# A change to a kernel

A Trainium2 kernel in raw Bass. Each change is traced through the code before it is run; then its result is given, and at the end why.

## The inputs

From the reference program:

~~~python
D_MODEL = 1024
BATCH = 1
SEQ = 1024
DEPTH = 1
DEC_BATCH = 8
DEC_SEQ = 4
PAST_LEN = 1024
PAGE_SIZE = 128
MIX_WIDTH = D_MODEL
GLA_WIDTH = MIX_WIDTH // 2
GLA_HEADS = 4
GLA_DV = GLA_WIDTH // GLA_HEADS
GLA_DK = GLA_DV // 2
GLA_KEY = GLA_HEADS * GLA_DK
GLA_GATE_RANK = 16
GLA_GATE_TAU = 16.0
GLA_CHUNK = 64
DSA_WIDTH = MIX_WIDTH - GLA_WIDTH
DSA_HEADS = 8
DSA_HEAD_DIM = DSA_WIDTH // DSA_HEADS
DSA_KV_HEADS = 2
DSA_KV_WIDTH = DSA_KV_HEADS * DSA_HEAD_DIM
IDX_HEADS = 4
IDX_DIM = 64
TOPK_MAX = 256
Q_BLOCK = 128
N_GROUPS = 4
EXPERTS_PER_GROUP = 4
N_EXPERTS = N_GROUPS * EXPERTS_PER_GROUP
TOP_K_IN_GROUP = 2
D_EXPERT = 256
EPS = 1e-6
IN_SIZES = (GLA_KEY, GLA_KEY, GLA_WIDTH, GLA_GATE_RANK, GLA_WIDTH,
            DSA_WIDTH, DSA_KV_WIDTH, DSA_KV_WIDTH, IDX_HEADS * IDX_DIM, IDX_DIM, IDX_HEADS)
IN_TOTAL = sum(IN_SIZES)
kernel_name = "hymba_gla_dsa_hmoe_adaln_step"
_gather_rows = jax.vmap(lambda a, i: a[i])
~~~

The reference program's inputs, by name, type and shape:

~~~text
x_prompt: float32 [1, 1024, 1024]
x_sample: float32 [8, 4, 1024]
cache_k: float32 [1, 80, 128, 2, 64]
cache_v: float32 [1, 80, 128, 2, 64]
cache_idx_k: float32 [1, 80, 128, 64]
state_gla: float32 [1, 8, 4, 64, 128]
page_table: int32 [8, 8]
c_prompt: float32 [1, 1024]
c_sample: float32 [8, 1024]
w_ada: float32 [1, 1024, 6144]
b_ada: float32 [1, 6144]
norm1_g: float32 [1, 1024]
w_in: float32 [1, 1024, 2644]
w_gla_gate2: float32 [1, 16, 256]
b_gla_gate: float32 [1, 256]
gla_norm_g: float32 [1, 128]
w_out: float32 [1, 1024, 1024]
norm2_g: float32 [1, 1024]
w_route_group: float32 [1, 1024, 4]
b_route_group: float32 [1, 4]
w_route_expert: float32 [1, 1024, 16]
b_route_expert: float32 [1, 16]
w_exp_gate: float32 [1, 16, 1024, 256]
w_exp_up: float32 [1, 16, 1024, 256]
w_exp_down: float32 [1, 16, 256, 1024]
final_norm_g: float32 [1024]
~~~

## The kernel

This version passes the check below. Parts that the changes do not touch are left out, as marked.

~~~python
from contextlib import ExitStack
import numpy as np
import concourse.bass as bass
from concourse import mybir
F32 = mybir.dt.float32
F16 = mybir.dt.float16
BF16 = mybir.dt.bfloat16
U16 = mybir.dt.uint16
I32 = mybir.dt.int32
ALU = mybir.AluOpType
ACT = mybir.ActivationFunctionType
AX = mybir.AxisListType
P = 128
# ... lines 14 to 18 left out
NS = NSEQ * DT
NT = SEQ // P
TILES = NT + 1
TOK = SEQ + NS
PAGES = 8
PAST = PAGES * P
LS = PAST + NS
# ... lines 26 to 31 left out
HD = 64
# ... lines 33 to 40 left out
assert BLOCKS == 4 * STREAM
# ... lines 42 to 49 left out
HIGH_BITS, LOW_BITS = 15, 16
# ... lines 51 to 56 left out
def constants():
# ... lines 58 to 61 left out
    parts = {
# ... lines 63 to 79 left out
        "low_bits": np.broadcast_to([2.0 ** (LOW_BITS - 1 - i) for i in range(LOW_BITS)], (P, LOW_BITS)),
# ... lines 81 to 83 left out
    place, at = {}, 0
# ... lines 85 to 88 left out
    bits = np.broadcast_to(np.array([1 << (30 - i) for i in range(HIGH_BITS)] + [BLK - 1, -BLK], np.int32), (P, HIGH_BITS + 2))
    return np.ascontiguousarray(table), place, np.ascontiguousarray(bits)
def projections():
    jobs = [("tm_dsa", i, 0) for i in range(TILES)]
    jobs += [("iq", m, c) for m in range(2) for c in range(2)]
    jobs += [("iq_samp", 0, 0)]
    first = len(jobs)
    jobs += [("glr", 0, c) for c in range(3)]
    jobs += [("gate", m, c) for m in range(2) for c in range(3)]
    jobs += [("gqk_part", 0, 0)] + [("gqk", m, c) for m in range(4) for c in range(3)]
    jobs += [("gv", 0, 0), ("gv_part", 0, 0)] + [("gv", i, 0) for i in range(1, TILES)]
    second = len(jobs)
    for i in range(TILES):
        jobs += [("gr", i, 0)] + [("dq", i - GQ, 0)] * (GQ <= i < 2 * GQ) + [("gr_part", 0, 0)] * (i == NT - 1)
    third = len(jobs)
    jobs += [("dq_part", 0, 0), ("dq", 0, 1)]
    jobs += [("dq", m, 2) for m in range(4)]
    jobs += [("dq", m, 1) for m in range(1, 4)]
    return jobs, first, second, third
INDEX_JOBS = [(i, s0, min(512, P * (i + 1) - s0)) for i in range(TOPK // P, NT) for s0 in range(0, P * (i + 1), 512)]
class Own:
    def __init__(self, engine, sem):
        self.engine, self.sem, self.n = engine, sem, 0
    def did(self, instruction):
        instruction.then_inc(self.sem, 1)
        self.n += 1
        return self.n
    def wait(self, n=None):
        self.engine.wait_ge(self.sem, self.n if n is None else n)
def hybrid_decoder_step(nc, place, a, a_out):
    jobs, first_gla, first_gr, first_dq = projections()
    n_jobs = len(jobs)
    job_of = {j: n for n, j in enumerate(jobs)}
    first_gqk = job_of["gqk_part", 0, 0]
    n_gqk = job_of["gv", 0, 0] - first_gqk
# ... lines 124 to 126 left out
    with ExitStack() as ctx:
        def sb(name, shape, dt=F32):
            return ctx.enter_context(nc.sbuf_tensor(name, shape, dt))
        def sem(name):
            return ctx.enter_context(nc.semaphore(name))
        def sems(name, n):
            return [sem(f"{name}{i}") for i in range(n)]
        n_const = sum(w for _, w in place.values())
        const = sb("const", [P, n_const])
# ... lines 136 to 138 left out
        bits = sb("bits", [P, HIGH_BITS + 2], I32)
        pages = sb("pages", [1, NSEQ * PAGES], I32)
        c_t = sb("c_t", [P, KT, QUAD])
        w_glr = sb("w_glr", [P, KT, QUAD])
        b_gate = sb("b_gate", [P, 2])
        gla_g = sb("gla_g", [P, 1])
        ss = sb("ss", [P, TILES])
        rstd = sb("rstd", [P, TILES])
        norm1_t = sb("norm1_t", [P, KT])
        shift1_t = sb("shift1_t", [P, KT, 1 + NSEQ])
        gain1_t = sb("gain1_t", [P, KT, 1 + NSEQ])
        iw = sb("iw", [P, TILES, GQ])
        ik_twice = sb("ik_twice", [P, 2, 2, HD])
        marks = sb("marks", [P, 2, LS], U16)
        REP, HT, W, KS, G = 0, 7168, 15616, 23808, 38208
        END = G + 10944
        mem = sb("mem", [P, END])
        def at(offset, *shape, r=P):
            n = int(np.prod(shape))
            assert offset + n <= END
            v = mem[0:r, offset:offset + n]
            if len(shape) == 1:
                return v
            names = "abcd"[:len(shape)]
            return v.rearrange(f"p ({' '.join(names)}) -> p {' '.join(names)}",
                               **{names[i]: shape[i] for i in range(1, len(shape))})
# ... lines 165 to 167 left out
        ada_m1 = at(KS + 6004, ADA_C)
# ... lines 169 to 172 left out
        dkv = at(KS, TILES, 256)
        dk_t = at(KS + 2304, TOK)
        ik_t = at(KS + 3360, TOK)
        iq_t = at(KS + 4416, 2, TOK)
        ik_rows = at(KS + 6528, TILES, HD)
        glr_t = at(KS + 7104, TOK)
        w_g2 = at(KS + 8160, 256)
        samp_part = at(KS + 7616, GW)
        out_part = at(G + 7168, 2, GW)
        MASK = KS + 8416
        mask_at = [MASK + P * (i * (i + 1) // 2) for i in range(TILES)]
        score = [at(mask_at[i], P * (i + 1)) for i in range(NT)] + [at(mask_at[NT], LS)]
        assert mask_at[NT] + LS <= G
        width_before = {i: sum(P * (k + 1) for k in range(2, i)) for i in range(2, TILES)}
        n_halves = width_before[NT] + LS
        assert KS + 3360 + n_halves // 2 <= KS + 6528
        halves = mem[:, KS + 3360:KS + 3360 + n_halves // 2].bitcast(U16)
        relu_out = at(G, GQ, 512)
        ik_seq_t = at(G + 2048, 2, PAST)
        relu_samp = at(G + 4096, 2, LS)
# ... lines 193 to 255 left out
        s_out_a = sem("s_stored_keys")
# ... lines 257 to 260 left out
        s_top = sem("s_topk_steps")
# ... lines 262 to 265 left out
        inter_rows = at(KS + 7104, 2, 2 * DV)
# ... lines 267 to 273 left out
        p_samp = at(G + 4224, 2, LS)
        dq_samp = at(REP + 6848, NSEQ, 32)
        attn_samp = at(REP, GQ * NS, r=NS)
        far_pages = at(KS + 3360, RING, PAGES, P)
        p_samp_t = at(REP + 2048, 2, PAGES + 1, P)
        GROUP_BLOCKS = NT + 1
        prob = [at(G + 4224, GQ, GROUP_BLOCKS * P), at(KS + 3360, GQ, GROUP_BLOCKS * P)]
# ... lines 281 to 289 left out
        assert KS <= X1
# ... lines 291 to 333 left out
        assert X_SLOT + 2 * D <= G
        slot_i = sb("slot_i", [P, 2 * TILES], I32)
        expert_i = sb("expert_i", [1, 2, STEPS], I32)
        is_new_i = sb("is_new_i", [1, 2, STEPS], I32)
# ... lines 338 to 341 left out
        ids_i = sb("ids_i", [P, STEPS], I32)
# ... lines 343 to 352 left out
        assert 2 * TILES * D <= X1
# ... lines 354 to 356 left out
        y_sq = at(G + 3584, D)
        top_t = sb("top_t", [P, 7], I32)
        top_try = sb("top_try", [P, 7], I32)
        top_keep = sb("top_keep", [P, 7], I32)
        top_keep_f = sb("top_keep_f", [P, 7])
        top_low = sb("top_low", [P, 7])
        top_try_low = sb("top_try_low", [P, 7])
        top_count = sb("top_count", [P, 7])
# ... lines 365 to 370 stand in the diff
        a_sum = sb("a_sum", [P, NT, 8])
        a_inv = at(G + 10368, 2 * NT * GQ)
# ... lines 373 to 378 stand in the diff
        s_o_samp = sem("s_o_samp")
        s_w_out_loaded = sem("s_w_out_loaded")
        s_o_samp_kept = sem("s_o_samp_kept")
        s_w_route_loaded = sem("s_w_route_loaded")
        s_x1 = sem("s_x1")
        s_experts_known = sem("s_experts_known")
        s_h2_turned = sem("s_h2_turned")
        s_h2 = sem("s_h2")
# ... lines 387 to 469 left out
        turns = [(k, slot, b) for k, (pair, n) in enumerate(groups) for slot in range(2) for b in range(pair[slot] + 1)]
        assert len(turns) == GROUP_BLOCKS * len(groups)
        def unit_of(u):
            k, slot, g, n = units[u]
            (hi, lo), half = groups[k]
            at_c = 0 if slot == 0 else P * (hi + 1)
            i = (hi, lo)[slot]
            return i, 2 * half + g, n, prob[k % 2][:, 2 * n + g, at_c:at_c + P * (i + 1)]
# ... lines 478 to 484 stand in the diff
        w_ada = a["w_ada"][0].rearrange("(k p) c -> k p c", p=P)
        w_in = a["w_in"][0].rearrange("(k p) c -> p k c", p=P)
        def find_pages(engine, b):
            return [engine.value_load(pages[0:1, b * PAGES + p:b * PAGES + p + 1], min_val=0, max_val=a["cache_k"].shape[1] - 1)
                    for p in range(PAGES)]
        def load_pages(engine, b, found, name, to, loaded):
            cache = a[name][0]
            for p, page in enumerate(found[b]):
                rows_of_page = cache[bass.ds(page, 1)]
                rows_of_page = rows_of_page.rearrange("a p d -> (a p) d" if len(rows_of_page.shape) == 3 else "a p n d -> (a p) (n d)")
                engine.dma_start(to[b][:, p, :] if to is ik_pages else to[:, b % RING, p, :], rows_of_page).then_inc(loaded[b % RING], 16)
        @block.sync
        def _(sp):
# ... lines 498 to 543 left out
            for n in range(2):
                sp.dma_start(state_in[:, :, n, :], a["state_gla"][0, :, 2 * n:2 * n + 2, :, :].rearrange("b a k v -> (a k) b v")).then_inc(s_st_in, 16)
            sp.wait_ge(s_proj, first_gr)
            for n in range(2):
                for g in range(GQ):
                    sp.dma_start(w_slot[1][:, :, (2 * g + n) * HD:(2 * g + n + 1) * HD],
                                 w_in[:, :, C_DQ + (GQ * n + g) * HD:C_DQ + (GQ * n + g + 1) * HD]).then_inc(s_w[1], 16)
            sp.wait_ge(s_proj, job_of["gr", NT, 0] + 1)
# ... lines 552 to 557 stand in the diff
            for b in (b for b in range(NSEQ) if b % RING < RING - 1):
                sp.wait_ge(s_k_pages_turned, b + 1)
                if b < RING:
                    load_pages(nc.sync, b, found, "cache_v", near_pages, s_kp)
                else:
                    load_pages(nc.sync, b, found, "cache_v", far_pages, s_far)
            sp.wait_ge(s_v_pages_used, 2)
            sp.dma_start(w_out[:, 0:4, :], a["w_out"][0, 0:GW, :].rearrange("(k p) c -> p k c", p=P)).then_inc(s_w_out_loaded, 16)
# ... lines 566 to 580 left out
            def load_gate_up(j, half, e, needed):
                for n, name in enumerate(("w_exp_gate", "w_exp_up")):
# ... lines 583 to 622 left out
        def _(pool):
# ... lines 624 to 643 left out
            pool.sem_inc(s_iw_spread, 1)
            key_rows = lambda t: a_out[t].rearrange("o s g p n d -> (o s g p) (n d)").rearrange("(g p) c -> p g c", p=P)
            pool.dma_start(key_rows("k_prompt"), dkv[:, 0:NT, 0:P]).then_inc(s_out_a, 16)
            pool.dma_start(key_rows("v_prompt"), dkv[:, 0:NT, P:2 * P]).then_inc(s_out_a, 16)
            pool.dma_start(a_out["idx_k_prompt"].rearrange("o s g p d -> (o s g p) d").rearrange("(g p) c -> p g c", p=P),
                           ik_rows[:, 0:NT, :]).then_inc(s_out_a, 16)
            pool.dma_start(a_out["k_sample"].rearrange("o b t n d -> (o b t) (n d)"), dkv[0:NS, NT, 0:P]).then_inc(s_out_a, 16)
            pool.dma_start(a_out["v_sample"].rearrange("o b t n d -> (o b t) (n d)"), dkv[0:NS, NT, P:2 * P]).then_inc(s_out_a, 16)
            pool.dma_start(a_out["idx_k_sample"].rearrange("o b t d -> (o b t) d"), ik_rows[0:NS, NT, :]).then_inc(s_out_a, 16)
# ... lines 653 to 661 left out
            pool.sem_inc(s_pool_prepared, 1)
# ... lines 663 to 679 left out
                                          K("seq_row", NS)[:, b:b + 1], None, ALU.mult)
            last.then_inc(s_own_rows, 1)
            pool.wait_ge(s_state, NT)
            for j in range(2):
                pool.dma_start(a_out["gla_state_prompt"][0, 0, 2 * j:2 * j + 2].rearrange("a k v -> (a k) v"), state[:, j, :]).then_inc(s_states_out, 16)
            pool.wait_ge(s_state_samp, 1)
            for j in range(2):
                pool.dma_start(a_out["gla_state_sample"][0, :, 2 * j:2 * j + 2].rearrange("b a k v -> (a k) b v"), state_in[:, :, j, :]).then_inc(s_states_out, 16)
# ... lines 688 to 693 stand in the diff
            pool.wait_ge(s_evac, job_of["dq", 3, 2] + 1)
            own.did(pool.memset(dq_samp[:, :], 0.0))
            own.wait()
            for n in range(2):
                for g in range(GQ):
                    head = (n * GQ + g) * DT
                    last = pool.tensor_copy(dq_samp[n * HD:(n + 1) * HD, :, head:head + DT],
# ... lines 701 to 744 left out
            for i in range(TILES):
                r = rows(i)
                for n, y in enumerate((y_a, y_b)):
                    at_pair = slot_i[0:r, n * TILES + i:n * TILES + i + 1]
                    pool.indirect_dma_start(y[0:r, i, :], None, y_of_slot, bass.IndirectOffsetOnAxis(at_pair, axis=0)).then_inc(s_yp[(i + 1) // 2], 16)
            pool.wait_ge(s_out_a, 16 * 6)
            pool.wait_ge(s_states_out, 64)
        @block.tensor
        def _(pe):
# ... lines 754 to 787 left out
            def project(n):
                kind, i, c = jobs[n]
# ... lines 790 to 816 left out
                elif kind in ("tm_dsa", "gv", "gr"):
                    parts = {"tm_dsa": [(w_dsa, 0, 256, 0), (w_dsa, C_IK - C_DKV, HD + GQ, 256)],
                             "gv": [(w_slot[1], 0, 512, 0)], "gr": [(w_slot[0], 0, 512, 0)]}[kind]
                    for w, c0, width, to in parts:
                        for k in range(KT):
                            mm = pe.matmul(bank[0:rows(i), to:to + width], h_t[:, k, cols(i)], w[:, k, c0:c0 + width],
# ... lines 823 to 866 left out
            def index_job(job):
                i, s0, width = INDEX_JOBS[job]
                for h in range(GQ):
# ... lines 870 to 873 left out
                    pe.matmul(psum[:, 4 + h, 0:width], iq_t[half, h // 2, cols(i)], ik_t[half, s0:s0 + width],
# ... lines 875 to 924 left out
            for c, (t0, n_t) in enumerate(TOKEN_CHUNKS):
# ... lines 926 to 930 left out
            for n in range(first_gla, first_gqk):
                project(n)
            for j in range(n_gqk):
                project(first_gqk + j)
                for n_pass, k in slices[j * len(slices) // n_gqk:(j + 1) * len(slices) // n_gqk]:
                    ada_products(ada_ring1, n_pass, k)
            for n in range(first_gqk + n_gqk, first_gr):
# ... lines 938 to 1067 left out
            for half in range(2):
# ... lines 1069 to 1073 left out
                pe.matmul(psum[:, half, 0:NS], visible, score[NT][0:NS, PAST:LS], start=False, stop=True).then_inc(s_samp_scores, 1)
            for half in range(2):
# ... lines 1076 to 1078 left out
                t = pe.transpose(psum[0:NS, 2 + half, 0:P], p_samp[:, half, PAST:LS], ident)
                t.then_inc(s_p_samp_turned, 1)
            def score_pair(u):
                i, g, _, _ = unit_of(u)
                _, slot, second, _ = units[u]
# ... lines 1084 to 1138 left out
            for m, (k, slot, b) in enumerate(turns):
# ... lines 1140 to 1267 left out
        def _(act):
            own = Own(act, s_own_act)
            copy = ACT.Copy
# ... lines 1271 to 1274 left out
            act.activation(norm1_t[:, :], c_turned[:, :, 1 + NSEQ], copy)
            act.wait_ge(s_ss, 1)
            act.activation(c_t[:, :, 0:1 + NSEQ], c_turned[:, :, 0:1 + NSEQ], copy).then_inc(s_ct, 1)
            def keep_ada(n_pass, m):
# ... lines 1279 to 1281 left out
                act.activation(m, psum[:, (2, 2, 3)[n_pass], :], copy).then_inc(s_ada_m, 1)
            act.wait_ge(s_const, 48)
            act.wait_ge(s_ss, 2)
            for g in range(TILES // 3):
                act.wait_ge(s_x[g], 48)
                own.wait()
                for i in range(3 * g, 3 * g + 3):
                    own.did(act.activation(x_sq[0:rows(i), i % 3, :], x_in[i][0:rows(i), :], ACT.Square, accum_out=ss[0:rows(i), i:i + 1]))
                own.wait()
                at_g = slice(3 * g, 3 * g + 3)
                own.did(act.activation(rstd[:, at_g], ss[:, at_g], ACT.Ln, scale=1.0 / D, bias=K("eps")))
                own.wait()
                act.activation(rstd[:, at_g], rstd[:, at_g], ACT.Exp, scale=-0.5).then_inc(s_rstd, 1)
# ... lines 1295 to 1297 left out
            for k in range(MOD_DVE, KT):
                last = act.activation(h_t[:, k, 0:SEQ], h_t[:, k, 0:SEQ], ACT.Identity, scale=gain1_t[:, k, 0:1], bias=shift1_t[:, k, 0:1])
            last.then_inc(s_h_t, 1)
            def keep(n):
                kind, i, c = jobs[n]
# ... lines 1303 to 1306 left out
                if kind == "tm_dsa":
                    if i >= 2:
                        act.wait_ge(s_k_tp, i - 1)
                    act.activation(dkv[0:r, i, :], bank[0:r, 0:256], copy)
                    act.activation(ik_rows[0:r, i, :], bank[0:r, 256:256 + HD], copy)
                    act.activation(iw[0:r, i, :], bank[0:r, 256 + HD:256 + HD + GQ], copy, scale=GQ ** -0.5)
                    k = act.activation(ik_twice[0:r, i % 2, :, :], bank[0:r, 256:256 + HD].unsqueeze(1).to_broadcast([r, 2, HD]), copy)
                elif kind == "iq":
                    k = act.activation(iq_t[:, i, t0:t0 + n_t], bank[:, 0:n_t], copy)
                elif kind == "iq_samp":
                    k = act.activation(iq_twice, bank[0:NS, 0:GQ * HD].rearrange("p (h d) -> p h d", h=GQ).unsqueeze(2).to_broadcast([NS, GQ, 2, HD]), copy)
                elif kind == "gqk":
                    if i < 2:
                        k = act.activation(gq_t[:, i, t0:t0 + n_t], bank[:, 0:n_t], copy, scale=DK ** -0.5)
                    else:
                        k = act.activation(gk_t[:, i - 2, t0:t0 + n_t], bank[:, 0:n_t], copy)
                elif kind == "glr":
                    k = act.activation(glr_t[:, t0:t0 + n_t], bank[:, 0:n_t], copy)
                elif kind.endswith("_part"):
                    k = act.activation(samp_part, bank, copy)
                elif kind == "gate":
                    k = act.activation(b_t[:, i, t0:t0 + n_t], bank[:, 0:n_t], ACT.Identity, bias=b_gate[:, i:i + 1])
                elif kind == "gv":
                    k = act.activation(gv[0:r, i, :], bank[0:r, :], copy)
# ... lines 1331 to 1334 left out
                elif kind == "dq":
                    k = act.activation(dq_t[:, i, t0:t0 + n_t], bank[:, 0:n_t], copy, scale=-(HD ** -0.5))
                k.then_inc(s_evac, 1)
            def keep_keys(i):
                act.wait_ge(s_k_tp, i + 1)
                r = rows(i)
                act.activation(dk_t[:, cols(i)], psum[:, 2 + i % 2, 0:r], copy)
                act.activation(ik_t[:, cols(i)], psum[:, 2 + i % 2, P:P + r], copy).then_inc(s_k_t, 1)
# ... lines 1343 to 1349 left out
            def relu_job(job):
                i, s0, width = INDEX_JOBS[job]
                for h in range(GQ):
# ... lines 1353 to 1356 left out
                    act.activation(relu_out[:, h, 0:width], psum[:, 4 + h, 0:width], ACT.Relu, scale=HD ** -0.5).then_inc(s_relu, 1)
            def keep_queries():
                act.wait_ge(s_ixs, IQ_TURNED)
                act.activation(iw_set, psum[:, 3, 0:2 * NS].rearrange("p (s t) -> p s t", s=2), copy)
                for h in range(GQ):
                    kept = act.activation(iq_own[:, :, h * DT:(h + 1) * DT], psum[:, 2, h * NS:(h + 1) * NS].rearrange("p (b t) -> p b t", b=NSEQ), copy)
                kept.then_inc(s_ixs_relu, 1)
            def relu_own():
                act.wait_ge(s_ixs, OWN_LOGITS)
                act.activation(relu_samp[:, :, PAST:LS], psum[:, 3, 2 * NS:4 * NS].rearrange("p (s t) -> p s t", s=2), ACT.Relu,
                               scale=HD ** -0.5).then_inc(s_ixs_relu, 1)
            def keep_ik(pair):
                if pair == 2:
                    act.wait_ge(s_ixs, SET_LOGITS)
                for c in range(2):
                    act.wait_ge(s_ikp_used, 2 * pair + c + 1)
                    act.activation(ik_seq_t[:, pair % 2, c * 512:(c + 1) * 512], psum[:, 2 + c, :], copy).then_inc(s_iks_t, 1)
            def relu_set(of_set):
                act.wait_ge(s_ixs, SET_LOGITS + of_set)
                act.activation(relu_samp[:, of_set, 0:PAST].rearrange("p (c n) -> p c n", c=2), psum[:, 0:2, :], ACT.Relu,
                               scale=HD ** -0.5).then_inc(s_ixs_relu, 1)
            sample_steps = [keep_queries, relu_own, lambda: keep_ik(0), lambda: keep_ik(1), lambda: relu_set(0),
                            lambda: keep_ik(2), lambda: keep_ik(3), lambda: relu_set(1)]
            for job in range(len(INDEX_JOBS)):
                relu_job(job)
                if job < len(sample_steps):
# ... lines 1383 to 1388 stand in the diff
            n = own.did(act.activation(tmp_t, b_t, ACT.Abs))
            own.wait(n)
            n = own.did(act.activation(tmp_t, tmp_t, ACT.Exp, scale=-1.0))
            own.wait(n)
# ... lines 1393 to 1398 stand in the diff
            act.activation(e_last, sums[:, :, :, P - 1], ACT.Exp, scale=1 / TAU)
            act.activation(e_seq, tmp_t[:, :, SEQ + DT - 1:TOK:DT], ACT.Exp, scale=1 / TAU)
# ... lines 1401 to 1406 stand in the diff
            own.wait(n)
            act.sem_inc(s_gate_act, 1)
# ... lines 1409 to 1417 stand in the diff
                own.wait(squared[i])
                act.activation(rstd_g[0:r, i, :], ss_g[0:r, i, :], ACT.Sqrt, scale=1.0 / DV, bias=K("eps", r)).then_inc(s_rstd_g, 1)
            for c in range(TILES):
                r = rows(c)
                act.wait_ge(s_gla_k_turned, c + 1)
                if c >= 2:
                    act.wait_ge(s_kv, c - 1)
                act.activation(k_rows[0:r, c % 2, :, :], psum[0:r, 4, 0:2 * P].rearrange("p (j k) -> p j k", j=2), copy).then_inc(s_gla_k_kept, 1)
# ... lines 1426 to 1430 left out
                if c == NT:
                    act.wait_ge(s_inter, 1)
                    act.activation(inter_rows.rearrange("p s v -> p (s v)"), psum[:, 3, :], copy).then_inc(s_inter_kept, 1)
                act.wait_ge(s_o, c + 1)
                act.wait_ge(s_kv, c + 1)
                if c >= 1:
                    own.wait(squared[-1])
                for h in range(H_GLA):
                    n = own.did(act.activation(squares[0:r, h * DV:(h + 1) * DV], psum[0:r, 5 + c % 2, h * DV:(h + 1) * DV], ACT.Square, accum_out=ss_g[0:r, c, h:h + 1]))
                squared.append(n)
# ... lines 1441 to 1447 stand in the diff
            act.wait_ge(s_proj, n_jobs)
            for b in range(NSEQ):
                act.wait_ge(s_k_pages_turned, b + 1)
                if b >= SET:
                    act.wait_ge(s_k_seq_used, 1)
                turned = psum[:, 0:2, :] if b % 2 else psum[:, 2:4, :]
                act.activation(k_seq_t[:, b % SET, :].rearrange("p (c n) -> p c n", c=2), turned, copy).then_inc(s_k_seq_t, 1)
            def keep_mix_g(i):
                r = rows(i)
                act.wait_ge(s_mix_g_turned, i + 1)
                act.activation(mix_t[:, 0:4, cols(i)], psum[:, 2 + i % 2, 0:4 * r].rearrange("p (k t) -> p k t", k=4), copy,
                               scale=gla_g[:, 0:1]).then_inc(s_mix_g_t, 1)
# ... lines 1460 to 1462 left out
            for half in range(2):
                act.wait_ge(s_samp_min, half + 1)
                act.activation(p_samp[:, half, 0:PAST].rearrange("p (c s) -> p c s", c=2), psum[:, 4 + 2 * half:6 + 2 * half, :], ACT.Exp,
                               scale=-1.0, bias=p_min[:, half:half + 1], accum_out=p_sum[:, 2 * half:2 * half + 1])
                act.activation(p_samp[:, half, PAST:LS], psum[:, half, 0:NS], ACT.Exp,
                               scale=-1.0, bias=p_min[:, half:half + 1], accum_out=p_sum[:, 2 * half + 1:2 * half + 2]).then_inc(s_p_samp_exp, 1)
            act.wait_ge(s_states_out, 64)
            act.wait_ge(s_mix_g, TILES)
            for half in range(2):
                act.wait_ge(s_p_samp_turned, half + 1)
                act.activation(p_samp_t[:, half, 0:PAGES, :].rearrange("p (c k) r -> p c (k r)", c=2), psum[:, 4 + 2 * half:6 + 2 * half, :], copy)
                act.activation(p_samp_t[0:NS, half, PAGES, :], psum[0:NS, 2 + half, 0:P], copy).then_inc(s_p_samp_t, 1)
            act.wait_ge(s_p_inv, 1)
            for half in range(2):
                act.wait_ge(s_o_samp, half + 1)
                act.activation(o_samp[:, half, :], psum[:, 4 + 2 * half, 0:P], copy, scale=p_sum[:, 2 * half:2 * half + 1]).then_inc(s_o_samp_rows, 1)
            for half in range(2):
                act.wait_ge(s_v_pages_used, half + 1)
                for n in range(2):
                    of_head = psum[n * HD:(n + 1) * HD, 5 + 2 * half, 0:P].rearrange("p (b n g t) -> p n g b t", b=SET, n=2, g=GQ)[:, n]
                    at_tokens = slice(SEQ + half * SET * DT, SEQ + (half + 1) * SET * DT)
                    for g in range(GQ):
                        kept = act.activation(mix_t[n * HD:(n + 1) * HD, 4 + g, at_tokens].rearrange("p (b t) -> p b t", t=DT), of_head[:, g], copy)
            kept.then_inc(s_o_samp_kept, 1)
            def exponent(u):
# ... lines 1488 to 1490 left out
                act.activation(x, x, ACT.Exp, scale=-1.0, bias=a_min[:, i, head:head + 1],
                               accum_out=a_sum[:, i, head:head + 1]).then_inc(s_exp, 1)
            def keep_turned(m):
# ... lines 1494 to 1496 left out
                act.activation(prob_t[:, m % 3, :], psum[:, 4 + m % 2, :], copy).then_inc(s_turn_kept, 1)
            def keep_o(k, slot):
                pair, half = groups[k]
                act.wait_ge(s_weighed, GROUP_BLOCKS * k + (pair[0] + 1 if slot == 0 else GROUP_BLOCKS))
                act.activation(mix_t[:, 4 + 2 * half:6 + 2 * half, cols(pair[slot])],
                               psum[:, 6 + slot, 0:2 * P].rearrange("p (g t) -> p g t", g=2), copy).then_inc(s_o_prompt, 1)
            KEPT_AFTER = 2
            o_after = {GROUP_BLOCKS * k + (pair[0] if slot == 0 else GROUP_BLOCKS - 1) + KEPT_AFTER: (k, slot)
                       for k, (pair, n) in enumerate(groups) for slot in range(2)}
            for u in range(PER_GROUP):
                exponent(u)
            for m, (k, slot, b) in enumerate(turns):
                step = m % GROUP_BLOCKS
                keep_turned(m)
                if m == len(turns) - 5:
                    act.wait_ge(s_out_part, 1)
                    act.activation(out_part, psum[:, 2:4, :], copy).then_inc(s_out_part_kept, 1)
# ... lines 1514 to 1520 left out
            def square2(i):
                r = rows(i)
                act.wait_ge(s_x1, i + 1)
                n = own.did(act.activation(h2_sq[0:r, :], x1[0:r, i, :], ACT.Square, accum_out=ss[0:r, i:i + 1]))
                own.wait(n)
                act.activation(rstd[0:r, i:i + 1], ss[0:r, i:i + 1], ACT.Sqrt, scale=1.0 / D, bias=K("eps", r)).then_inc(s_rstd2, 1)
            def keep_h2(i):
# ... lines 1528 to 1531 left out
                act.activation(h2_t[:, i % 2, :, 0:r].rearrange("p (c k) t -> p c k t", c=2),
                               psum[:, 4:6, 0:4 * r].rearrange("p c (k t) -> p c k t", k=4), copy).then_inc(s_h2_t, 1)
            def keep_logits(i):
                r = rows(i)
                act.wait_ge(s_logits, i + 1)
                act.activation(logit[0:r, i, :], psum[0:r, 6, 0:20], copy).then_inc(s_logits_kept, 1)
# ... lines 1538 to 1548 left out
            act.activation(ids_i[:, :], psum[:, 2, 0:STEPS], copy).then_inc(s_ids_known, 1)
            def keep_x(j):
# ... lines 1551 to 1553 left out
                act.activation(x_slot_t[:, j % 2, :, :].rearrange("p (c k) t -> p c (k t)", c=2), psum[:, 0:2, :], copy).then_inc(s_x_slot_t, 1)
            keep_x(0)
            for j in range(STEPS):
# ... lines 1557 to 1563 left out
                if j == 0:
                    act.wait_ge(s_ids_turned, 2)
                    act.activation(weight_of.rearrange("p n j -> p (n j)"), psum[:, 5, 0:2 * STEPS], copy).then_inc(s_ids_known, 1)
# ... lines 1567 to 1569 left out
                act.activation(hid_t[:, u, :, :], psum[:, 4 + u, 0:2 * P].rearrange("p (m t) -> p m t", m=2), copy).then_inc(s_hid_t, 1)
            for i in range(TILES):
                r = rows(i)
                act.wait_ge(s_y_sum, i + 1)
                n = own.did(act.activation(y_sq[0:r, :], x1[0:r, i, :], ACT.Square, accum_out=y_ss[0:r, i:i + 1]))
                own.wait(n)
                act.activation(y_rstd[0:r, i:i + 1], y_ss[0:r, i:i + 1], ACT.Sqrt, scale=1.0 / D, bias=K("eps", r)).then_inc(s_y_rstd, 1)
        @block.vector
        def _(dve):
# ... lines 1579 to 1604 left out
            dve.sem_inc(s_mod1, 1)
# ... lines 1606 to 1614 left out
            for job, (i, s0, width) in enumerate(INDEX_JOBS):
                to = score[i][:, s0:s0 + width]
                for h in range(GQ):
# ... lines 1618 to 1620 left out
                    x, w = relu_out[:, h, 0:width], iw[:, i, h:h + 1]
                    if h == 0:
                        k = dve.tensor_scalar(to, x, w, None, ALU.mult)
                    else:
                        k = dve.scalar_tensor_tensor(to, x, w, to, ALU.mult, ALU.add)
                    k.then_inc(s_ix_sum, 1)
                    n += 1
                if s0 + width == P * (i + 1):
                    dve.wait_ge(s_ix_sum, n)
# ... lines 1630 to 1635 stand in the diff
                    i, r, width = rowsets[j]
                    if step >= 2:
                        own.wait(start + step - 1)
                    own.did(dve.tensor_scalar(marks[0:r, j % 2, 0:width].bitcast(F16), score[i][0:r, 0:width], cuts[j], None,
                                              compare, ALU.add, accum_out=top_count[0:r, j:j + 1]))
            def choose_sign(sets):
                some = slice(sets[0], sets[-1] + 1)
                own.wait()
                count_above([0.0] * n_sets, ALU.is_ge, sets)
                own.wait()
                own.did(dve.tensor_scalar(top_sign[:, some], top_count[:, some], float(TOPK), None, ALU.is_ge))
                own.wait()
                for j in sets:
                    width = rowsets[j][2]
                    own.did(dve.tensor_scalar(top_want[:, j:j + 1], top_sign[:, j:j + 1], float(TOPK - (width - TOPK + 1)),
                                              float(width - TOPK + 1), ALU.mult, ALU.add))
# ... lines 1652 to 1654 left out
                for j in sets:
                    i, r, width = rowsets[j]
                    own.did(dve.tensor_scalar(score[i][0:r, 0:width], score[i][0:r, 0:width], top_sign[0:r, j:j + 1], None, ALU.mult))
            own.did(dve.memset(top_count[:, :], 0.0))
            own.did(dve.memset(top_t[:, :], 0))
            dve.wait_ge(s_score, NT - 2)
            choose_sign(range(n_sets - 1))
            dve.wait_ge(s_ixs_sum, 1)
            own.did(dve.tensor_copy(score[NT][0:NS, 0:512], psum[0:NS, 4, :]))
            own.did(dve.tensor_copy(score[NT][0:NS, 512:PAST], psum[0:NS, 5, :]))
            dve.tensor_tensor(score[NT][0:NS, PAST:LS], psum[0:NS, 7, 0:NS], K("samp_hidden", NS), ALU.subtract).then_inc(s_score, 1)
            dve.wait_ge(s_score, NT - 2 + 1)
            choose_sign(range(n_sets - 1, n_sets))
            own.wait()
            high = [halves[0:r, width_before[i]:width_before[i] + width].bitcast(BF16) for i, r, width in rowsets]
            low = [halves[0:r, width_before[i]:width_before[i] + width] for i, r, width in rowsets]
            for j, (i, r, width) in enumerate(rowsets):
# ... lines 1672 to 1683 stand in the diff
                    dve.wait_ge(s_top, bit * steps + 1)
# ... lines 1685 to 1697 stand in the diff
                dve.wait_ge(s_pool_prepared, 1)
                n = own.did(dve.scalar_tensor_tensor(b_t.rearrange("p j t -> p (j t)"), b_t.rearrange("p j t -> p (j t)"), 0.0,
                                                     tmp_t.rearrange("p j t -> p (j t)"), ALU.min, ALU.subtract))
                own.wait(n)
                for j in range(2):
                    n = own.did(dve.tensor_tensor_scan(tmp_t[:, j, :], reset16[:, :], b_t[:, j, :], 0.0, ALU.mult, ALU.add))
                own.wait(n)
                sums = tmp_t[:, :, 0:SEQ].rearrange("p j (c t) -> p j c t", t=P)
# ... lines 1706 to 1710 left out
                n = own.did(dve.tensor_copy(b_t[:, :, SEQ:TOK], tmp_t[:, :, SEQ:TOK]))
                own.wait(n)
                dve.wait_ge(s_gate_act, GATE_ENDS)
                dve.sem_inc(s_gate_dve, 1)
            BITS_BEFORE_GATES = 3
            seek_high(0, BITS_BEFORE_GATES)
            centre_gates()
# ... lines 1718 to 1723 stand in the diff
                if j >= 2:
                    own.wait(joined[j - 2])
                else:
                    joined = []
                own.did(dve.scalar_tensor_tensor(mark, high[j], cut, own_low, ALU.is_equal, ALU.mult))
                own.wait()
# ... lines 1730 to 1739 stand in the diff
                    low_bit = K("low_bits")[:, bass.ds(bit, 1)].to_broadcast([P, n_sets])
                    at_0 = bit * low_steps + base
                    dve.wait_ge(s_top, at_0)
# ... lines 1743 to 1753 stand in the diff
            dve.tensor_tensor(gq_t, gq_t, tmp_t, ALU.mult).then_inc(s_gate_dve, 1)
            dve.wait_ge(s_gate_act, EXP_K)
            dve.tensor_tensor(gk_t, gk_t, b_t, ALU.mult).then_inc(s_gate_dve, 1)
            dve.wait_ge(s_pool_prepared, 2)
            def mix_gla(i):
                r = rows(i)
                o = gv[0:r, i, :].rearrange("p (h v) -> p h v", h=H_GLA)
# ... lines 1761 to 1768 left out
            for c in range(TILES):
# ... lines 1770 to 1784 left out
                if c < NT:
                    seek_low(c * LOW_BITS // NT, (c + 1) * LOW_BITS // NT)
# ... lines 1787 to 1794 left out
                else:
                    mix_gla(c - 1)
                    dve.wait_ge(s_o, TILES)
                    for q, bank in enumerate((2, 3, 4, 7)):
                        s2 = state_in[:, 2 * q:2 * q + 2, :, :].rearrange("p b j v -> p (b j v)")
                        n = own.did(dve.tensor_tensor(s2, s2, psum[:, bank, :], ALU.add))
                    own.wait(n)
                    for j in range(2):
                        s2 = dve.tensor_tensor(state_in[:, :, j, :], state_in[:, :, j, :], e_seq[:, j, :].unsqueeze(2).to_broadcast([P, NSEQ, DV]), ALU.mult)
                    s2.then_inc(s_state_samp, 1)
# ... lines 1805 to 1810 stand in the diff
            own.did(dve.tensor_scalar(top_keep_f[:, :], top_t[:, :].bitcast(F32), 2.0 ** -126, None, ALU.is_ge))
            own.wait()
            own.did(dve.tensor_tensor(top_cut[:, :], top_t[:, :].bitcast(F32), top_keep_f[:, :], ALU.mult))
            own.wait()
            own.did(dve.tensor_tensor(top_cut[:, :], top_cut[:, :], top_sign[:, :], ALU.mult))
            for j, (i, r, width) in enumerate(rowsets):
                own.did(dve.tensor_scalar(score[i][0:r, 0:width], score[i][0:r, 0:width], top_sign[0:r, j:j + 1], None, ALU.mult))
            own.wait()
            count_above([top_cut[0:r, j:j + 1] for j, (i, r, width) in enumerate(rowsets)], ALU.is_gt)
            own.wait()
            own.did(dve.tensor_scalar(top_want[:, :], top_count[:, :], -1.0, float(TOPK), ALU.mult, ALU.add))
            for j, (i, r, width) in enumerate(rowsets):
                x, cut = score[i][0:r, 0:width], top_cut[0:r, j:j + 1]
                mark, run = marks[0:r, 0, 0:width].bitcast(F16), marks[0:r, 1, 0:width].bitcast(F16)
# ... lines 1825 to 1830 left out
                own.did(dve.scalar_tensor_tensor(mark, run, top_want[0:r, j:j + 1], mark, ALU.is_le, ALU.mult))
# ... lines 1832 to 1846 left out
            def mask_and_min(u):
                i, g, n, x = unit_of(u)
                k = units[u][0]
                width = P * (i + 1)
# ... lines 1851 to 1856 left out
                banks = psum[:, score_bank(u):score_bank(u) + (width + 511) // 512, :].rearrange("p c s -> p (c s)")[:, 0:width]
# ... lines 1858 to 1876 left out
            dve.wait_ge(s_out_a, 16 * 6)
# ... lines 1878 to 1883 left out
            def gate_add(i):
# ... lines 1885 to 1889 left out
                dve.sem_inc(s_x1_summed, 1)
# ... lines 1891 to 1912 left out
            def over(x, *shape):
                for _ in range(len(shape) + 1 - len(x.shape)):
# ... lines 1915 to 1939 left out
            dve.sem_inc(s_groups_centred, 1)
            dve.wait_ge(s_ranks, 1)
            step(dve.tensor_scalar(blocks_i, psum[:, 1, 0:NE], float(BLK - 1), None, ALU.add))
            step(dve.tensor_tensor(blocks_i, blocks_i, bits[:, HIGH_BITS + 1:HIGH_BITS + 2].to_broadcast([P, NE]), ALU.bitwise_and))
# ... lines 1944 to 1946 left out
            dve.tensor_scalar(ended[0:BLOCKS, :], blocks_end[0:BLOCKS, :], K("block_col", BLOCKS)[:, 0:1], None,
                              ALU.is_le, ALU.add, accum_out=expert_col[0:BLOCKS, :]).then_inc(s_routed, 1)
# ... lines 1949 to 1954 left out
            step(dve.tensor_tensor(pair_low_i, pair_low_i, bits[:, HIGH_BITS:HIGH_BITS + 1].to_broadcast([P, 2 * TILES]), ALU.bitwise_and))
# ... lines 1956 to 1965 left out
            dve.sem_inc(s_slots_marked, 1)
            dve.wait_ge(s_ranks, 3)
            blocks = expert_f.rearrange("p h j -> p (h j)")
            step(dve.tensor_scalar(blocks[0:1, :], psum[0:1, 3, 0:BLOCKS], float(NE - 1), None, ALU.min))
# ... lines 1970 to 1972 left out
            dve.sem_inc(s_experts_known, 1)
# ... lines 1974 to 1981 left out
            dve.sem_inc(s_slots_marked, 1)
            step(dve.tensor_scalar(row_of_slot, pair_block, float(BLK * STREAM), None, ALU.is_ge))
            for n in (2, 3):
                step(dve.scalar_tensor_tensor(row_of_slot, pair_block, float(n * BLK * STREAM), row_of_slot, ALU.is_ge, ALU.add))
            step(dve.scalar_tensor_tensor(row_of_slot, row_of_slot, float(BLK - 4 * BLK * STREAM), pair_low, ALU.mult, ALU.add))
# ... lines 1987 to 2052 left out
~~~

## The check

Each version is built for the chip and then run in the instruction-level simulator with its race detector on. The run must end, and the outputs must be finite and agree with the reference within bounds. A version can fail by a data race, a semaphore race, a deadlock, NaN or inf, wrong values, a read of memory that it has not written, or a refusal by the build. The simulator fills memory that was never written with NaN and refuses most reads of bytes that still belong to an earlier tile.

## Change 1, to the kernel above

~~~diff
--- before.py
+++ after.py
@@ -365,6 +365,11 @@
         top_want = sb("top_want", [P, 7])
         top_sign = sb("top_sign", [P, 7])
         top_cut = sb("top_cut", [P, 7])
+        samp_shift = sb("samp_shift", [NS, 1])
+        samp_signs = sb("samp_signs", [NS, 1])
+        samp_keep = sb("samp_keep", [NS, 1])
+        samp_bound = sb("samp_bound", [NS, 1])
+        samp_found = sb("samp_found", [NS, 1])
         p_min = sb("p_min", [P, 4])
         p_sum = sb("p_sum", [P, 4])
         a_min = sb("a_min", [P, NT, 8])
@@ -373,6 +378,8 @@
         y_ss = at(G + 10816, TILES)
         y_rstd = at(G + 10832, TILES)
         s_k_pages_turned = sem("s_k_pages_turned")
+        s_samp_key = sem("s_samp_key")
+        s_samp_found = sem("s_samp_found")
         s_mix_g_t = sem("s_mix_g_t")
         s_v_pages_used = sem("s_v_pages_used")
         s_p_samp_turned = sem("s_p_samp_turned")
@@ -478,7 +485,7 @@
         def score_bank(u):
             k, slot, g, n = units[u]
             return 2 * n + (g if slot == 1 else 0)
-        TOP_STEPS = HIGH_BITS * (TILES - 2 + 5) + 1 + LOW_BITS * (TILES - 2 + 4)
+        TOP_STEPS = HIGH_BITS * (NT - 2 + 5) + 1 + LOW_BITS * (NT - 2 + 4)
         block = ctx.enter_context(nc.Block())
         rows_of = lambda ap: ap.rearrange("a b d -> (a b) d")
         x_dram = lambda i: a["x_prompt"][0, i * P:(i + 1) * P, :] if i < NT else rows_of(a["x_sample"])
@@ -552,6 +559,7 @@
             for b in range(RING - 1):
                 load_pages(nc.sync, b, found, "cache_k", near_pages, s_kp)
             sp.wait_ge(s_top, TOP_STEPS)
+            sp.wait_ge(s_samp_found, 2)
             sp.wait_ge(s_ada_stored[1], 64)
             for b in range(RING, NSEQ - 1):
                 load_pages(nc.sync, b, found, "cache_k", far_pages, s_far)
@@ -688,6 +696,7 @@
             pool.wait_ge(s_proj, job_of["gr", NT, 0] + 1)
             load_pages(nc.gpsimd, RING - 1, found, "cache_k", near_pages, s_kp)
             pool.wait_ge(s_top, TOP_STEPS)
+            pool.wait_ge(s_samp_found, 2)
             pool.wait_ge(s_out_a, 16 * 6)
             pool.wait_ge(s_ada_stored[1], 64)
             load_pages(nc.gpsimd, NSEQ - 1, found, "cache_k", far_pages, s_far)
@@ -1383,6 +1392,26 @@
                     sample_steps[job]()
             act.wait_ge(s_ix_sum, GQ * len(INDEX_JOBS))
             first_gv = job_of["gv", 0, 0]
+            samp_at = sum(P * (i + 1) for i in range(2, NT))
+            samp_halves = halves[0:NS, samp_at:samp_at + LS]
+            samp_keys = (samp_halves.bitcast(mybir.dt.int16), samp_halves)
+            samp_marks = at(KS + 6528, LS // 2, r=NS).bitcast(BF16)
+            def samp_bit(phase, i):
+                n_bits = (HIGH_BITS, LOW_BITS)[phase]
+                if i == 0:
+                    act.wait_ge(s_samp_key, phase + 1)
+                    if phase == 0:
+                        act.wait_ge(s_out_a, 16 * 6)
+                own.wait(own.did(act.activation(samp_marks, samp_keys[phase], ACT.Sign, bias=samp_shift[:, 0:1], accum_out=samp_signs[:, 0:1])))
+                own.wait(own.did(act.activation(samp_keep[:, :], samp_signs[:, :], ACT.Sign, bias=samp_bound[:, 0:1])))
+                if i + 1 < n_bits:
+                    own.wait(own.did(act.activation(samp_shift[:, :], samp_keep[:, :], ACT.Identity, scale=-2.0 ** (n_bits - 2 - i),
+                                                    bias=samp_shift[:, 0:1])))
+                else:
+                    own.wait(own.did(act.activation(samp_keep[:, :], samp_keep[:, :], copy, scale=0.5)))
+                    act.activation(samp_found[:, :], samp_shift[:, :], ACT.Identity, scale=-1.0, bias=samp_keep[:, 0:1]).then_inc(s_samp_found, 1)
+            samp_bits = [(phase, i) for phase, n_bits in enumerate((HIGH_BITS, LOW_BITS)) for i in range(n_bits)]
+            samp_next = iter(samp_bits)
             for n in range(first_gla, first_gqk):
                 keep(n)
             act.wait_ge(s_evac, first_gqk)
@@ -1393,6 +1422,8 @@
             act.activation(tmp_t, tmp_t, ACT.Ln, bias=K("one")).then_inc(s_gate_act, 1)
             for n in range(first_gqk, first_gqk + 5):
                 keep(n)
+                if n >= first_gqk + 2:
+                    samp_bit(*next(samp_next))
             act.wait_ge(s_gate_dve, GATE_SUMS)
             sums = tmp_t[:, :, 0:SEQ].rearrange("p j (c t) -> p j c t", t=P)
             act.activation(e_mid, sums[:, :, :, P // 2 - 1], ACT.Exp, scale=1 / TAU)
@@ -1401,6 +1432,7 @@
             act.activation(e_rest, e_rest, ACT.Exp, scale=1 / TAU).then_inc(s_gate_act, 1)
             for n in range(first_gqk + 5, first_gqk + 7):
                 keep(n)
+                samp_bit(*next(samp_next))
             act.wait_ge(s_gate_dve, GATE_CENTRED)
             act.activation(tmp_t, b_t, ACT.Exp, scale=1 / TAU).then_inc(s_gate_act, 1)
             n = own.did(act.activation(b_t, b_t, ACT.Exp, scale=-1 / TAU))
@@ -1409,9 +1441,14 @@
             keep_ada(1, ada_m1)
             for n in range(first_gqk + 7, first_gv + 1):
                 keep(n)
+                if n < first_gv:
+                    for _ in range(1 if jobs[n][2] == 2 else 2):
+                        samp_bit(*next(samp_next))
             keep_ada(2, ada_m1)
             for n in range(first_gv + 1, first_gr):
                 keep(n)
+                if n >= first_gr - 7:
+                    samp_bit(*next(samp_next))
             squared = []
             def rstd_gla(i):
                 r = rows(i)
@@ -1441,7 +1478,11 @@
                 act.activation(gv[0:r, c, :], psum[0:r, 5 + c % 2, :], copy).then_inc(s_o_kept, 1)
                 if c >= 1:
                     rstd_gla(c - 1)
+                if c < NT:
+                    for _ in range(2 if c == 0 else 1):
+                        samp_bit(*next(samp_next))
             rstd_gla(TILES - 1)
+            assert next(samp_next, None) is None
             act.wait_ge(s_own_rows, 1)
             for n in range(first_dq, n_jobs):
                 keep(n)
@@ -1630,6 +1671,7 @@
                     dve.tensor_tensor(score[i][:, i * P:], score[i][:, i * P:], K("future"), ALU.subtract).then_inc(s_score, 1)
             rowsets = [(i, P, P * (i + 1)) for i in range(2, NT)] + [(NT, NS, LS)]
             n_sets = len(rowsets)
+            n_tiles = n_sets - 1
             def count_above(cuts, compare, sets=range(n_sets)):
                 start = own.n
                 for step, j in enumerate(sets):
@@ -1672,12 +1714,16 @@
                 own.did(dve.tensor_copy(high[j], score[i][0:r, 0:width].bitcast(BF16)[:, 1:2 * width:2]))
             own.wait()
             def count_halves(base, values, cuts):
-                for j, (i, r, width) in enumerate(rowsets):
+                for j, (i, r, width) in enumerate(rowsets[:n_tiles]):
                     if j >= 2:
                         dve.wait_ge(s_top, base + j - 1)
                     dve.tensor_scalar(marks[0:r, j % 2, 0:width].bitcast(values[j].dtype), values[j], cuts[0:r, j:j + 1], None,
                                       ALU.is_ge, ALU.add, accum_out=top_count[0:r, j:j + 1]).then_inc(s_top, 1)
-            steps = n_sets + 5
+            own.did(dve.tensor_scalar(samp_bound[:, :], top_want[0:NS, n_tiles:n_sets], -2.0, float(LS + 1), ALU.mult, ALU.add))
+            own.did(dve.memset(samp_shift[:, :], 0.5 - 2.0 ** (HIGH_BITS - 1)))
+            own.wait()
+            dve.sem_inc(s_samp_key, 1)
+            steps = n_tiles + 5
             dve.tensor_copy(top_try[:, :], top_t[:, :]).then_inc(s_top, 1)
             def seek_high(first, last):
                 with dve.Fori(first, last) as bit:
@@ -1685,13 +1731,13 @@
                     dve.tensor_tensor(top_try[:, :], top_t[:, :], bits[:, bass.ds(bit, 1)].to_broadcast([P, n_sets]), ALU.bitwise_or).then_inc(s_top, 1)
                     dve.wait_ge(s_top, bit * steps + 2)
                     count_halves(bit * steps + 2, high, top_try[:, :].bitcast(F32))
-                    dve.wait_ge(s_top, bit * steps + 2 + n_sets)
+                    dve.wait_ge(s_top, bit * steps + 2 + n_tiles)
                     dve.tensor_tensor(top_keep_f[:, :], top_count[:, :], top_want[:, :], ALU.is_ge).then_inc(s_top, 1)
-                    dve.wait_ge(s_top, bit * steps + 3 + n_sets)
+                    dve.wait_ge(s_top, bit * steps + 3 + n_tiles)
                     dve.tensor_scalar(top_keep[:, :], top_keep_f[:, :], -1.0, None, ALU.mult).then_inc(s_top, 1)
-                    dve.wait_ge(s_top, bit * steps + 4 + n_sets)
+                    dve.wait_ge(s_top, bit * steps + 4 + n_tiles)
                     dve.tensor_tensor(top_try[:, :], top_try[:, :], top_keep[:, :], ALU.bitwise_and).then_inc(s_top, 1)
-                    dve.wait_ge(s_top, bit * steps + 5 + n_sets)
+                    dve.wait_ge(s_top, bit * steps + 5 + n_tiles)
                     dve.tensor_tensor(top_t[:, :], top_t[:, :], top_try[:, :], ALU.bitwise_or).then_inc(s_top, 1)
             def centre_gates():
                 dve.wait_ge(s_gate_act, SOFTPLUS)
@@ -1718,6 +1764,11 @@
             seek_high(BITS_BEFORE_GATES, HIGH_BITS)
             dve.wait_ge(s_top, HIGH_BITS * steps + 1)
             for j, (i, r, width) in enumerate(rowsets):
+                if j == n_tiles:
+                    dve.wait_ge(s_samp_found, 1)
+                    own.did(dve.tensor_scalar(top_t[0:NS, j:j + 1], samp_found[:, :], 65536.0, None, ALU.mult))
+                    own.did(dve.memset(samp_shift[:, :], 0.5 - 2.0 ** (LOW_BITS - 1)))
+                    own.wait()
                 cut = top_t[0:r, j:j + 1].bitcast(F32)
                 own_low = score[i][0:r, 0:width].bitcast(U16)[:, 0:2 * width:2]
                 mark = marks[0:r, j % 2, 0:width]
@@ -1730,10 +1781,12 @@
                 own.did(dve.tensor_scalar(low[j], high[j], cut, 65535.0, ALU.is_gt, ALU.mult))
                 own.wait()
                 joined.append(own.did(dve.tensor_tensor(low[j], low[j], mark, ALU.add)))
+            own.wait()
+            dve.sem_inc(s_samp_key, 1)
             own.did(dve.memset(top_low[:, :], 0.0))
             own.wait()
             base = HIGH_BITS * steps + 1
-            low_steps = n_sets + 4
+            low_steps = n_tiles + 4
             assert TOP_STEPS == LOW_BITS * low_steps + base
             def seek_low(first, last):
                 with dve.Fori(first, last) as bit:
@@ -1743,11 +1796,11 @@
                     dve.tensor_tensor(top_try_low[:, :], top_low[:, :], low_bit, ALU.add).then_inc(s_top, 1)
                     dve.wait_ge(s_top, at_0 + 1)
                     count_halves(at_0 + 1, low, top_try_low[:, :])
-                    dve.wait_ge(s_top, at_0 + 1 + n_sets)
+                    dve.wait_ge(s_top, at_0 + 1 + n_tiles)
                     dve.tensor_tensor(top_keep_f[:, :], top_count[:, :], top_want[:, :], ALU.is_ge).then_inc(s_top, 1)
-                    dve.wait_ge(s_top, at_0 + 2 + n_sets)
+                    dve.wait_ge(s_top, at_0 + 2 + n_tiles)
                     dve.tensor_tensor(top_keep_f[:, :], top_keep_f[:, :], low_bit, ALU.mult).then_inc(s_top, 1)
-                    dve.wait_ge(s_top, at_0 + 3 + n_sets)
+                    dve.wait_ge(s_top, at_0 + 3 + n_tiles)
                     dve.tensor_tensor(top_low[:, :], top_low[:, :], top_keep_f[:, :], ALU.add).then_inc(s_top, 1)
             dve.wait_ge(s_evac, first_gqk + n_gqk)
             dve.wait_ge(s_gate_act, EXP_Q)
@@ -1805,6 +1858,9 @@
             mix_gla(TILES - 1)
             dve.wait_ge(s_top, TOP_STEPS)
             own.did(dve.tensor_copy(top_try[:, :], top_low[:, :]))
+            own.wait()
+            dve.wait_ge(s_samp_found, 2)
+            own.did(dve.tensor_copy(top_try[0:NS, n_tiles:n_sets], samp_found[:, :]))
             own.wait()
             own.did(dve.tensor_tensor(top_t[:, :], top_t[:, :], top_try[:, :], ALU.bitwise_or))
             own.wait()
~~~

### Trace

1. The hunks in order.
   - Five SBUF tensors of shape [NS, 1]: `samp_shift`, `samp_signs`, `samp_keep`, `samp_bound`, `samp_found`.
   - Two semaphores: `s_samp_key`, `s_samp_found`.
   - `TOP_STEPS` now counts `NT - 2` row sets.
   - sync and gpsimd each gain `wait_ge(s_samp_found, 2)` before far pages are loaded over KS+3360.
   - ScalarE gains `samp_bit`, called from five loops. It reads the sample part of `halves` and writes `samp_marks` at KS+6528.
   - VectorE: `count_halves` covers six sets, the step constants use `n_tiles`, two increments of `s_samp_key` appear, and the sample column of `top_t` and `top_try` is filled from `samp_found`.

2. Step counts. NT = 8, so `n_sets` = 7 and `n_tiles` = 6. `TOP_STEPS` = 15·11 + 1 + 16·10 = 326. `steps` = 11, `base` = 166 and `low_steps` = 10, so the assert gives 160 + 166 = 326.
   - A high trip has the or, 6 counts, keep, negate, and, or: 11 increments, with waits at +2+6, +3+6, +4+6 and +5+6.
   - Trip 0 starts at `s_top` = 1, trip 7 at 78, and trip 14 ends at 166.
   - A low trip has 1 + 6 + 3 = 10 increments; the last ends at 326.
   These counts close.

3. Number of `samp_bit` calls. `n_gqk` = 13 (`gqk_part` and twelve `gqk`).
   - First loop, offsets 2, 3, 4: 3 calls. Second loop, offsets 5, 6: 2, total 5.
   - Third loop, offsets 7 to 12, which are (2,0), (2,1), (2,2), (3,0), (3,1), (3,2): 2+2+1+2+2+1 = 10, total 15.
   - The gv loop: `first_gr` = `first_gv` + 10, so offsets 3 to 9 give 7, total 22.
   - The c loop: 2 for c = 0 and 1 for c = 1 to 7 give 9, total 31.
   The list holds 15 + 16 = 31, so `assert next(samp_next, None) is None` holds. The high phase ends exactly at the last `gqk` job.

4. Can the handshake deadlock? ScalarE first waits for `s_samp_key` 1 at `first_gqk + 2`. VectorE increments it before `seek_high(0, 3)`, after the sample scores. Those need ScalarE work from the index-job loop, which is earlier in ScalarE's order.
   - VectorE's `centre_gates` needs SOFTPLUS, incremented before the first `samp_bit`. Its later gate ends follow ScalarE bits needing only key 1 and `s_out_a`.
   - VectorE waits for `s_samp_found` 1 at j = 6. ScalarE reaches that after GATE_SUMS and GATE_CENTRED, both produced before `seek_high(3, 15)`.
   - ScalarE waits for key 2 at `first_gr - 7`. VectorE gives it before its wait on `s_evac`.
   - `s_out_a` comes from six gpsimd DMAs issued before `pool.sem_inc(s_pool_prepared, 1)`. Some waits in front of those DMAs are left out.
   - `s_samp_found` 2 is sent in c = 7, before VectorE's final wait for it.
   No cycle appears in the printed lines.

5. Arithmetic of the high phase. The start is `0.5 - 2^14`. Sign is taken of an integer plus a half-integer, so it is never zero. The sum is 2·count − 1056, and the bound is −2·want + 1057. Their sum is 2(count − want) + 1, positive exactly when count ≥ want.
   - i = 0 moves the threshold by 2^13, i = 7 by 2^6, i = 13 by 1. At i = 14, found = T − 0.5 ± 0.5, that is T or T − 1.
   - Positive bf16 bits read as int16 are ordered like the values; negative values are negative integers and fall below every tested T ≥ 1. This agrees with the former bf16 comparison on finite scores.
   - `samp_found * 65536` is below 2^31 with at most 15 significant bits, exact into int32.

6. The low phase starts at 2^15, steps 2^14 down to 1 at i = 14, and finishes at i = 15. Keys up to 65535 and half-integer shifts are exact in fp32. The Trainium skill's ScalarE pages give fp32 computation, one fused scale-and-bias rounding and fp32 accumulator sums. Only ±1 goes to the bf16 `samp_marks`, which nothing reads.

7. Does the stale column 6 do harm? `top_count` column 6 keeps its value from `choose_sign`, so `top_t` column 6 may collect every bit, a NaN pattern if seen as fp32. In `seek_high` only columns 0 to 5 serve as cuts; column 6 meets bitwise operations alone. Rows 0 to 31 are overwritten before `cut = top_t[0:r, j:j + 1].bitcast(F32)`. Rows above 31 have count 0 from the memset against want 801, so they stay 0. `top_low` column 6 is finite and `top_try` is overwritten from `samp_found`. Closed.

8. Order on the small tensors.
   - `samp_bound` and `samp_shift` are followed by `own.wait()` and then `dve.sem_inc(s_samp_key, 1)`, so both the writes and the `high` copies have landed.
   - ScalarE waits after each dependent instruction; the last, to `samp_found`, carries its own increment.
   - VectorE rewrites `samp_shift` and the sample halves only after `s_samp_found` 1, whose instruction was the last reader of `samp_shift`.
   - Phase 1 rewrites of `samp_keep` and `samp_found` come after key 2, which VectorE sends after its read and `own.wait()`.
   Each semaphore has one incrementing engine and its waits are monotonic.

9. Bytes of `samp_marks`: KS+6528 to KS+7056, 528 fp32 words or 1056 bf16. They lie in `ik_rows`, KS+6528 to KS+7104.
   - `act.wait_ge(s_out_a, 16 * 6)` covers the output DMAs. The Trainium skill's DMA page makes the full count the sign that all data landed, and six DMAs of 16 is all that feeds it in the printed lines.
   - `halves` ends at KS+3360+2640 = KS+6000. `ada_m1` receives one 512-column bank, ending at KS+6516. `iq_t` ends at KS+6528, and `inter_rows` and `glr_t` start at KS+7104. Some `at()` lines are left out.
   - The sample keys start at element 4224 of `halves`, after six tile sets, matching `width_before[NT]`.

10. Later overwriters. Far pages and `prob[1]` start at KS+3360. sync and gpsimd wait for `s_samp_found` 2, and VectorE waits for it before the final cut. ScalarE's last mark write is waited before that increment. Closed for the printed writers.

11. Legality. Inputs are int16 and uint16 in SBUF, biases are fp32 [32, 1], all from partition 0; Sign is among the functions the Trainium skill lists for ScalarE. Reusing `accum_out` targets occurs already with `ss`, squared twice without a clear. Five one-element tensors hold 20 bytes of data per partition; the total cannot be formed.

12. Weighing: counts, arithmetic and handshake all close. The riskiest new access is ScalarE's write of `samp_marks` over `ik_rows`, closed by the `s_out_a` wait; residual doubt sits in left-out readers of that region and in the int16 operand. The forecast is a pass.

Verdict before the run: it passes the check (chance of passing: 83 in 100).

### Result

The version passed the check. It also gave the right result on a Trainium2 chip.

## Why change 1 passed

A near version produced NaN or inf:

~~~text
NonfiniteError: top_t has 15 nan elements, 46.875%
~~~

From that version to this one:

~~~diff
--- before.py
+++ after.py
@@ -1394,5 +1394,6 @@
             first_gv = job_of["gv", 0, 0]
             samp_at = sum(P * (i + 1) for i in range(2, NT))
-            samp_keys = halves[0:NS, samp_at:samp_at + LS]
+            samp_halves = halves[0:NS, samp_at:samp_at + LS]
+            samp_keys = (samp_halves.bitcast(mybir.dt.int16), samp_halves)
             samp_marks = at(KS + 6528, LS // 2, r=NS).bitcast(BF16)
             def samp_bit(phase, i):
@@ -1402,5 +1403,5 @@
                     if phase == 0:
                         act.wait_ge(s_out_a, 16 * 6)
-                own.wait(own.did(act.activation(samp_marks, samp_keys, ACT.Sign, bias=samp_shift[:, 0:1], accum_out=samp_signs[:, 0:1])))
+                own.wait(own.did(act.activation(samp_marks, samp_keys[phase], ACT.Sign, bias=samp_shift[:, 0:1], accum_out=samp_signs[:, 0:1])))
                 own.wait(own.did(act.activation(samp_keep[:, :], samp_signs[:, :], ACT.Sign, bias=samp_bound[:, 0:1])))
                 if i + 1 < n_bits:
~~~

The easiest break is how ScalarE reads the high halves. The `samp_keys` tuple keeps it right: phase 0 uses `samp_halves.bitcast(mybir.dt.int16)`, phase 1 the unsigned view. `high[j]` holds bf16 bits, so a negative score's pattern is at least 32768 unsigned but negative as int16. Tested thresholds run from 1 to 32767. With int16 every negative score falls below them, as in the former bf16 comparison; the sum plus `samp_bound` is 2(count − want) + 1, positive exactly when the count suffices.

The near version read both phases unsigned, so every negative score counted at every threshold. In a row whose negatives alone reach want, all 15 bits are kept and `samp_found` is 32767. Times 65536 that is the pattern 0x7FFF0000, a NaN when `top_t` is read through `bitcast(F32)` as `cut`. The message's 15 elements are 46.875% of 32, the sample rows of column `n_tiles`. Likely these rows kept sign 1 and want 256 with at least 256 negatives; flipped rows want 801. The low-phase keys reach 65535 and need the unsigned view.

The deciding rule, that integer order must match bf16 order over the tested range, follows from the code and the bit format; the message confirms it.

The trace in hindsight. The forecast was right. Step 5 decided it: positive bf16 bits as int16 order like the values and negatives fall below every tested T, which is exactly what the near version lost. Recounted: `TOP_STEPS` 326, 31 `samp_bit` calls, `halves` ending at KS+6000, marks from KS+6528 to KS+7056. Step 9's `ada_m1` end and step 4's waits before the output DMAs rested on left-out lines. The simulator pass settles the doubts about left-out readers of the marks region and the int16 operand for the check; the chip's right result supports that one run on hardware.

To carry over. When a threshold search over float bit patterns moves to an engine that compares them as integers, check the view's signedness for each phase: sign-carrying halves need a signed view, and keys up to 65535 an unsigned one.
